# A change to a kernel

A Trainium2 kernel in Tile. Each change is traced through the code before it is run; then its result is given, and at the end why.

## The inputs

From the reference program:

~~~python
D_MODEL = 1024
BATCH = 1
SEQ = 128
DEPTH = 2
DEC_BATCH = 1
DEC_SEQ = 512
PAST_LEN = 128
GRID_W = 64
ROPE_BASE = 10000.0
EPS = 1e-6
Q_BLOCK = 128
H_A = 4
DK_A = 64
DV_A = 128
GATE_RANK = 16
GATE_TAU = 16.0
CHUNK = 64
W_A = H_A * DV_A
H_B = 8
Q_RANK = 384
KV_RANK = 256
NOPE_B = 64
ROPE_B = 32
V_B = 64
QK_B = NOPE_B + ROPE_B
W_B = H_B * V_B
H_C = 4
D_C = 64
W_C = H_C * 2 * D_C
D_FF = 4 * D_MODEL
N_BRANCH = 3
IN_WIDTHS = (H_A * DK_A, H_A * DK_A, W_A, W_A, 2 * GATE_RANK, Q_RANK, KV_RANK, ROPE_B, H_C * 2 * D_C, H_C * 2 * D_C, W_C, N_BRANCH * D_MODEL)
IN_COLS = sum(IN_WIDTHS)
kernel_name = 'hybrid_gla_mla_diff_prefix_dit_step'
~~~

The reference program's inputs, by name, type and shape:

~~~text
x_prompt: float32 [1, 128, 1024]
x_sample: float32 [1, 512, 1024]
state_gla: float32 [1, 2, 2, 4, 64, 128]
cache_mla_ckv: float32 [1, 2, 128, 256]
cache_mla_krope: float32 [1, 2, 128, 32]
cache_diff_k: float32 [1, 2, 128, 4, 2, 64]
cache_diff_v: float32 [1, 2, 128, 4, 128]
c: float32 [1, 1024]
c_ctx: float32 [1024]
w_mod: float32 [2, 1024, 6144]
b_mod: float32 [2, 6144]
g_norm1: float32 [2, 1024]
g_norm2: float32 [2, 1024]
w_in: float32 [2, 1024, 6848]
w_gla_a2: float32 [2, 2, 16, 256]
b_gla_a: float32 [2, 2, 256]
g_gla_out: float32 [2, 128]
g_mla_qa: float32 [2, 384]
g_mla_kva: float32 [2, 256]
w_mla_uq: float32 [2, 384, 768]
w_mla_uk: float32 [2, 256, 512]
w_mla_uv: float32 [2, 256, 512]
g_mla_q: float32 [2, 96]
g_mla_k: float32 [2, 96]
g_diff_q: float32 [2, 64]
g_diff_k: float32 [2, 64]
lam_qk: float32 [2, 4, 64]
g_diff_sub: float32 [2, 128]
w_o_gla: float32 [2, 512, 1024]
w_o_mla: float32 [2, 512, 1024]
w_o_diff: float32 [2, 512, 1024]
w_out: float32 [2, 1024, 1024]
w_mlp1: float32 [2, 1024, 4096]
w_mlp2: float32 [2, 4096, 1024]
~~~

## The kernel

This version passes the check below. Parts that the changes do not touch are left out, as marked.

~~~python
import math
from contextlib import ExitStack, contextmanager
import numpy as np
import concourse.bacc as bacc
import concourse.bass as bass
import concourse.tile as tile
from concourse import mybir
from concourse.bass_utils import run_bass_kernel_spmd
F32 = mybir.dt.float32
F32R = mybir.dt.float32r
I32 = mybir.dt.int32
U8 = mybir.dt.uint8
AF = mybir.ActivationFunctionType
ALU = mybir.AluOpType
AX = mybir.AxisListType
PSUM = bass.MemoryType.PSUM
DRAM = bass.MemoryType.DRAM
D = 1024
DEPTH = 2
NL = 512
NP = 128
T = NL + NP
EPS = 1e-6
GRID_W = 64
HALVES = ((0, 256), (256, 640))
PARTS = (((0, 256, 0),), ((256, 512, 0), (512, 640, 1)))
LEVELS = (64, 32, 16, 8, 4, 2)
VEC = 32
TAGS = {
# ... lines 30 to 33 left out
    "nlam": ("tab", 1), "ghalf": ("tab", 1), "gsub": ("tab", 1), "gqk": ("tab", 1),
    "x": ("x", 8), "sqacc": ("nrm", 1), "sqt": ("nrm", 2), "nt": ("nrm", 3),
    "ya": ("gla", 2), "yb": ("yb", 2), "yc": ("dif", 3), "pd0": ("dif", 4), "pd1": ("dif", 2), "gth": ("gth", 3),
    "qdn": ("lat", 5), "kvn": ("lat", 5), "junk": ("lat", 1), "ckvc": ("lat", 1), "latp": ("lat", 2),
    "latq": ("latT", 6), "latk": ("latT", 4),
    "gla_q": ("gla", 1), "gla_k": ("gla", 1), "gla_es": ("gla", 1), "gla_p": ("gla", 10), "gla_v": ("gla", 5),
# ... lines 40 to 45 left out
    "rt1_32": ("tab", 1), "rt2_32": ("tab", 1), "rt1_64": ("dif", 1), "rt2_64": ("dif", 1),
    "tabdq": ("dif", 1), "tabdk": ("dif", 1), "df_q": ("dif", 5), "df_k": ("dfr", 5), "df_v": ("dif", 10),
    "df_sq": ("dif", 1), "df_qh": ("dif", 2), "df_ql": ("dif", 2), "df_kh": ("dif", 2), "df_kl": ("dif", 2),
    "df_kc": ("dif", 2), "df_vc": ("dif", 2), "df_at": ("dif", 3), "df_pp0": ("dif", 1), "df_pp1": ("dif", 1),
    "df_atp": ("dif", 2), "df_ysq": ("dif", 1), "df_yn": ("dif", 2),
    "yin": ("mrg", 2), "yh": ("mrg", 4), "yl": ("mrg", 4), "th": ("mrg", 2), "mh": ("mo", 8), "ml": ("mo", 8),
    "xin": ("xin", 2), "mjunk": ("mj", 1), "mraw": ("st", 6), "mrow": ("st", 2), "uh": ("mlp", 8), "ul": ("mlp", 8), "relu": ("mlp", 3),
}
PSB = {"pm": {"condb": 1, "g": 4}, "pn": {"g": 8}, "pgla": {"g": 2, "go": 4, "gt": 2}, "patt": {"g": 3, "sc": 2, "y": 1}}
ROW = 448
class Net:
    def __init__(self, nc, tc, a):
        self.nc, self.tc, self.a = nc, tc, a
    def S(self, shape, dt, name):
        pool, bufs = TAGS[name] if name in TAGS else ("small", 2)
        return self.pools[pool].tile(list(shape), dt, name=name, tag=name, bufs=bufs)
    def P(self, shape, name):
        if name == "t":
            name = "g"
        return self.ps.tile(list(shape), F32, name=name, tag=name, bufs=PSB[self.psn][name])
    def load_w(self, src, shape, eng=None):
        nc = self.nc
        c = "wx"[self.turn % 2] if "w2" in self.open else "w"
        self.turn += 1
        raw = self.S(shape, F32, c + "raw")
        nc.sync.dma_start(raw, src)
        hi = self.S(shape, F32R, c + "hi")
        lo = self.S(shape, F32R, c + "lo")
        nc.scalar.copy(hi, raw)
        (eng or nc.vector).tensor_tensor(lo, raw, hi.bitcast(F32), op=ALU.subtract)
        return hi, lo
    def mm3(self, out, wh, wl, xh, xl, first, last):
        mm = self.nc.tensor.matmul
        mm(out, wh, xh, start=first, stop=False)
        mm(out, wh, xl, start=False, stop=False)
        mm(out, wl, xh, start=False, stop=last)
    def gemm(self, out, ws, hs, c0, c1):
        n = len(hs)
        for k in range(n):
            (wh, wl), (xh, xl) = ws[k], hs[k]
            self.mm3(out, wh, wl, xh[:, c0:c1], xl[:, c0:c1], k == 0, k == n - 1)
    def gemm_nat(self, out, ws, hs, t0):
        n = len(hs)
        for k in range(n):
            (wh, wl), (xh, xl) = ws[k], hs[k]
            self.mm3(out, xh[:, t0:t0 + 128], xl[:, t0:t0 + 128], wh, wl, k == 0, k == n - 1)
    def rsqrt(self, out, ss, inv_n, n):
        nc = self.nc
        v = self.S([128, n], F32, f"rq_v{n}")
        nc.vector.tensor_scalar(v, ss, inv_n, EPS, op0=ALU.mult, op1=ALU.add)
        t = self.S([128, n], F32, f"rq_t{n}")
        nc.vector.tensor_scalar(t.bitcast(I32), v.bitcast(I32), 1, None, op0=ALU.logical_shift_right)
        nc.vector.tensor_scalar(out.bitcast(I32), t.bitcast(I32), -1.0, float(0x5F3759DF), op0=ALU.mult, op1=ALU.add)
        for _ in range(3):
            nc.vector.tensor_tensor(t, out, out, op=ALU.mult)
            nc.vector.scalar_tensor_tensor(t, t, -0.5, v, op0=ALU.mult, op1=ALU.mult)
            nc.vector.scalar_tensor_tensor(out, t, 1.5, out, op0=ALU.add, op1=ALU.mult)
    def split(self, src, n_free, hi, lo):
        nc = self.nc
        nc.scalar.copy(hi, src)
        nc.vector.tensor_tensor(lo, src, hi.bitcast(F32), op=ALU.subtract)
    def fill(self, n):
        while n > 0 and self.fillq:
            if next(self.fillq[0], self) is self:
                self.fillq.pop(0)
            else:
                n -= 1
    @staticmethod
    def drain(g):
        for _ in g:
            pass
    def consts(self):
        nc, a = self.nc, self.a
        C = lambda shape, name, dt=F32: self.cst.tile(list(shape), dt, name=name)
        self.ident = C([128, 128], "ident")
# ... lines 121 to 125 left out
        self.one = C([128, 1], "one")
        nc.vector.memset(self.one, 1.0)
        self.modv = [C([128, 48, 2], f"modv{l}") for l in range(DEPTH)]
        self.moda = [C([128, 48, 2], f"moda{l}") for l in range(DEPTH)]
    def consts2(self):
        nc, a = self.nc, self.a
        C = lambda shape, name, dt=F32: self.cst.tile(list(shape), dt, name=name)
        self.tri = C([128, 128], "tri")
        nc.sync.dma_start(self.tri, a["tri"])
        self.mask = C([128, len(LEVELS), 128], "mask", U8)
        for i in range(len(LEVELS)):
            m = self.S([128, 128], F32, "maskf")
            nc.sync.dma_start(m, a["mask"][:, i])
            nc.vector.tensor_copy(self.mask[:, i], m)
        self.rope = C([128, 4, 192], "rope")
        nc.sync.dma_start(self.rope, a["rope"])
    def cond(self):
        nc = self.nc
        self.csil = self.cst.tile([128, 16], F32, name="csil")
        nc.sync.dma_start(self.csil, self.a["cond"])
        th = self.S([128, 16], F32, "cth")
        nc.scalar.activation(th, self.csil, AF.Tanh, scale=0.5)
        nc.vector.scalar_tensor_tensor(self.csil, th, 1.0, self.csil, op0=ALU.add, op1=ALU.mult)
        nc.vector.tensor_scalar(self.csil, self.csil, 0.5, None, op0=ALU.mult)
    def cond_rows(self):
        cb = self.P([128, 16, 128], "condb")
        for j in range(16):
            self.nc.tensor.matmul(cb[:, j], self.csil[:, j:j + 1].to_broadcast([128, 128]), self.ident)
        self.condb = cb.rearrange("p (s j) n -> p s (j n)", s=2)
    def mod_tile(self, l, i):
        nc = self.nc
        w = self.S([128, 1024], F32, "wraw")
        nc.sync.dma_start(w, self.a["wmod"][l, i])
        for s in range(2):
            junk = self.S([128, 1024], F32, "mjunk")
            nc.vector.tensor_tensor_reduce(
                out=junk, in0=w, in1=self.condb[:, s], scale=1.0, scalar=0.0,
                op0=ALU.mult, op1=ALU.add, accum_out=self.modv[l][:, i, s:s + 1])
        if i % 8 == 7:
            self.mod_fin(l, i - 7, 8)
    def mod_first(self):
        nc = self.nc
        for b, i0 in enumerate((8, 0, 12, 4)):
            p = self.P([128, 512], "g")
            for j in range(2):
                w = self.S([128, 4, 512], F32, "mraw")
                nc.sync.dma_start(w, self.a["wmods"][b, j])
                for k in range(4):
                    nc.tensor.matmul(p[0:2], self.csil[:, j * 4 + k::8], w[:, k],
                                     start=(j + k == 0), stop=(j + k == 4))
            row = self.S([2, 512], F32, "mrow")
            nc.scalar.copy(row, p[0:2])
            p = self.P([128, 4, 2], "g")
            for i in range(4):
                nc.tensor.transpose(p[:, i], row[:, i * 128:i * 128 + 128], self.ident[0:2, 0:2])
            nc.vector.tensor_copy(self.modv[0][:, i0:i0 + 4], p)
            self.mod_fin(0, i0, 4)
    def mod_fin(self, l, i0, n):
        nc = self.nc
        kind = i0 // 8
# ... lines 186 to 189 left out
        if kind in (1, 4):
# ... lines 191 to 194 left out
        if kind == 2:
            nc.vector.tensor_scalar(self.moda[l][:, sl], self.moda[l][:, sl], 0.5, None, op0=ALU.mult)
    def mod_some(self, n):
        for _ in range(n):
            if self.pending:
                self.mod_tile(*self.pending.pop(0))
    def stat_begin(self):
        self.sq = self.S([128, T], F32, "sqacc")
        self.sq_first = {0: True, 1: True}
    def stat_add(self, x, half):
        nc = self.nc
        c0, c1 = HALVES[half]
        if self.sq_first[half]:
            nc.scalar.activation(self.sq[:, c0:c1], x[:, c0:c1], AF.Square)
            self.sq_first[half] = False
            return
        t = self.S([128, 384], F32, "sqt")
        nc.scalar.activation(t[:, :c1 - c0], x[:, c0:c1], AF.Square)
        nc.vector.tensor_tensor(self.sq[:, c0:c1], self.sq[:, c0:c1], t[:, :c1 - c0], op=ALU.add)
    def norm(self, l, which, xs):
        nc = self.nc
        oa, ob = (8, 0) if which == 0 else (32, 24)
        hh = [self.S([128, T], F32R, "hh") for k in range(8)]
        hl = [self.S([128, T], F32R, "hl") for k in range(8)]
        for half, (c0, c1) in enumerate(HALVES):
            nt = (c1 - c0) // 128
            st = self.P([128, 512], "g")
            for i in range(nt):
                nc.tensor.matmul(st[:, i:i + 1], self.sq[:, c0 + i * 128:c0 + i * 128 + 128], self.one)
            r = self.S([128, nt], F32, f"nr{nt}")
            self.rsqrt(r, st[:, :nt], 1.0 / D, nt)
            bc = self.P([128, 512], "g")
            for i in range(nt):
                nc.tensor.matmul(bc[:, i * 128:i * 128 + 128], r[:, i:i + 1].to_broadcast([128, 128]), self.ident)
            for k in range(8):
                t = self.S([128, 384], F32, "nt")
                for p0, p1, s in PARTS[half]:
                    tp, sh = t[:, p0 - c0:p1 - c0], self.moda[l][:, ob + k, s:s + 1]
                    nc.vector.scalar_tensor_tensor(
                        tp, bc[:, p0 - c0:p1 - c0], self.moda[l][:, oa + k, s:s + 1], xs[k][:, p0:p1],
                        op0=ALU.mult, op1=ALU.mult)
                    nc.scalar.activation(hh[k][:, p0:p1], tp, AF.Identity, bias=sh)
                    nc.vector.scalar_tensor_tensor(
                        hl[k][:, p0:p1], tp, sh, hh[k][:, p0:p1].bitcast(F32), op0=ALU.add, op1=ALU.subtract)
        return list(zip(hh, hl))
    def tables(self, l):
        nc = self.nc
        row = self.S([128, ROW], F32, "rowb")
        nc.sync.dma_start(row, self.a["row"][l:l + 1].to_broadcast([128, ROW]))
        self.row = row
        self.tab = {}
        self.rope_tables((("mq", 128, 32, 128), ("mk", 160, 32, 128)))
        lp = row[:, 192:448].rearrange("p (a b c) -> p a b c", a=2, b=2)
        pr = self.S([128, 2, 64], F32, "lampr")
        nc.vector.tensor_tensor(pr, lp[:, :, 0], lp[:, :, 1], op=ALU.mult)
        ls = self.S([128, 2], F32, "lams")
        nc.vector.tensor_reduce(out=ls, in_=pr, axis=AX.X, op=ALU.add)
        nc.scalar.activation(ls, ls, AF.Exp)
        self.nlam = self.S([128, 1], F32, "nlam")
        lam_init = 0.8 - 0.6 * math.exp(-0.3 * l)
        nc.vector.scalar_tensor_tensor(
            self.nlam, ls[:, 1:2], -lam_init, ls[:, 0:1], op0=ALU.add, op1=ALU.subtract)
        self.lam_init = lam_init
    def rope_tables(self, which):
        nc = self.nc
        for nm, g0, n, o in which:
# ... lines 261 to 272 left out
    def rotate(self, out, x, tab, tt, grp, n, eng):
# ... lines 274 to 276 left out
        t2 = self.S([128, grp, n], F32, f"rt2_{n}")
        eng.tensor_tensor(t1, x, cs[:, tt, 0].unsqueeze(1).to_broadcast([128, grp, n]), op=ALU.mult)
        for b in range(2):
            for hf in range(2):
                i0 = hf * 2 * q + (1 - b) * q
                o0 = hf * 2 * q + b * q
                eng.tensor_tensor(
                    t2[:, :, o0:o0 + q], x[:, :, i0:i0 + q],
                    cs[:, tt, 1, o0:o0 + q].unsqueeze(1).to_broadcast([128, grp, q]), op=ALU.mult)
        eng.tensor_tensor(out, t1, t2, op=ALU.add)
    def proj_tail(self, l, h):
        nc = self.nc
        w = [self.load_w(self.a["wn2"][l, j], [128, 4, 192]) for j in range(2)]
        ws = [(w[k // 4][0][:, k % 4], w[k // 4][1][:, k % 4]) for k in range(8)]
        self.qdn = [self.S([128, 384], F32, "qdn") for t in range(5)]
        self.krn = self.S([128, 5, 32], F32, "krn")
        self.aan = self.S([128, 5, 33], F32, "aan")
        nc.vector.memset(self.aan[:, :, 32:33], 1.0)
        for tt in range(5):
            p = self.P([128, 512], "g")
            self.gemm_nat(p[:, :192], ws, h, tt * 128)
            nc.scalar.copy(self.qdn[tt][:, 256:384], p[:, 0:128])
            nc.vector.tensor_copy(self.krn[:, tt], p[:, 128:160])
            nc.vector.tensor_copy(self.aan[:, tt, 0:32], p[:, 160:192])
        nc.sync.dma_start(self.a["o_kr"][l], self.krn[:, 4])
    def proj_nat(self, l, idx, h, outs):
        nc = self.nc
        w = [self.load_w(self.a["wn"][l, idx, j], [128, 4, 256]) for j in range(2)]
        ws = [(w[k // 4][0][:, k % 4], w[k // 4][1][:, k % 4]) for k in range(8)]
        for tt in range(5):
            p = self.P([128, 512], "g")
            self.gemm_nat(p[:, :256], ws, h, tt * 128)
            nc.scalar.copy(outs[tt], p[:, :256])
            yield
    def gla_gates(self, l):
        nc = self.nc
# ... lines 313 to 326 left out
        nc.scalar.activation(e, e, AF.Ln, bias=1.0)
# ... lines 328 to 375 left out
        st = self.S([128, 4, 4, 128], F32, "gla_es")
        st = [st[:, c] for c in range(4)]
# ... lines 378 to 408 left out
        self.st = st
    def gla_chunk(self, l, c):
# ... lines 411 to 414 left out
        A = self.S([128, 4, 128], F32, "gla_A")
        def lv(ap, h):
            return ap.rearrange("p a (n u h) -> p a n u h", u=2, h=h)
# ... lines 418 to 458 left out
        sq = self.S([128, 4, 128], F32, "gla_o")
# ... lines 460 to 464 left out
        on = self.S([128, 4, 128], F32, "gla_o")
        nc.vector.tensor_tensor(on, o, r.unsqueeze(2).to_broadcast([128, 4, 128]), op=ALU.mult)
# ... lines 467 to 473 left out
    def gla_chunks(self, l):
        self.qz = {}
        for h in LEVELS:
            z = self.S([128, 4, 128], F32, f"gla_z{h}")
            zv = z.rearrange("p a (n u h) -> p a n u h", u=2, h=h)
            nc = self.nc
            nc.gpsimd.memset(zv[0:64, :, :, 0], 0.0)
            nc.gpsimd.memset(zv[64:128, :, :, 1], 0.0)
            self.qz[h] = z
        for c in range(5):
            self.gla_chunk(l, c)
            self.fill(FG)
    def mla_down(self, l, h):
        nc = self.nc
        self.kvn = [self.S([128, 256], F32, "kvn") for t in range(5)]
        self.drain(self.proj_nat(l, 2, h, self.kvn))
        self.drain(self.proj_nat(l, 3, h, [q[:, 0:256] for q in self.qdn]))
    def mla_latent(self, l):
        nc = self.nc
        ss = self.S([128, 3, 5], F32, "mla_ss")
        for tt in range(5):
            for i, (src, n) in enumerate(((self.qdn[tt], 384), (self.kvn[tt], 256), (self.krn[:, tt], 32))):
                j = self.S([128, 384], F32, "junk")
                nc.scalar.activation(j[:, :n], src, AF.Square, accum_out=ss[:, i, tt:tt + 1])
        self.sskr = self.S([128, 6], F32, "sskr")
        nc.vector.tensor_copy(self.sskr[:, 0:4], ss[:, 2, 0:4])
        nc.vector.tensor_copy(self.sskr[:, 5:6], ss[:, 2, 4:5])
        r = self.S([128, 2, 5], F32, "mla_r")
        self.rsqrt(r[:, 0], ss[:, 0], 1.0 / 384, 5)
        self.rsqrt(r[:, 1], ss[:, 1], 1.0 / 256, 5)
        for tt in range(5):
            nc.vector.tensor_scalar(self.qdn[tt], self.qdn[tt], r[:, 0, tt:tt + 1], None, op0=ALU.mult)
            nc.vector.tensor_scalar(self.kvn[tt], self.kvn[tt], r[:, 1, tt:tt + 1], None, op0=ALU.mult)
        self.qdT, self.ckvT = [], []
        cc = self.S([128, 2, 128], F32, "ckvc")
        nc.sync.dma_start(cc, self.a["ckvc"][l])
        for i in range(5):
            isq = i < 3
            src, f = (self.qdn, i) if isq else (self.kvn, i - 3)
            g = self.vec[:, l, (17 if isq else 20) + f:][:, 0:1]
            n = T if isq else T + 128
            hi = self.S([128, n], F32R, "latq" if isq else "latk")
            lo = self.S([128, n], F32R, "latq" if isq else "latk")
            p = self.P([128, 4, 128], "t")
            for tt in range(4):
                nc.tensor.transpose(p[:, tt], src[tt][:, f * 128:f * 128 + 128], self.ident)
            pv = p.rearrange("p a b -> p (a b)")
            nc.scalar.mul(hi[:, 0:512], pv, g)
            nc.vector.scalar_tensor_tensor(
                lo[:, 0:512], pv, g, hi[:, 0:512].bitcast(F32), op0=ALU.mult, op1=ALU.subtract)
            p = self.P([128, 4, 128], "t")
            nc.tensor.transpose(p[:, 0], src[4][:, f * 128:f * 128 + 128], self.ident)
            o0 = 512
            if not isq:
                self.split(cc[:, f], 128, hi[:, 512:640], lo[:, 512:640])
                o0 = 640
            f32 = self.S([128, 128], F32, "latp")
            nc.scalar.mul(f32, p[:, 0], g)
            self.split(f32, 128, hi[:, o0:o0 + 128], lo[:, o0:o0 + 128])
            if isq:
                self.qdT.append((hi, lo))
            else:
                self.ckvT.append((hi, lo))
                nc.sync.dma_start(self.a["o_ckv"][l, :, f], f32)
        self.krg = self.S([128, 6, 32], F32, "krg")
        krc = self.S([128, 32], F32, "krc")
        nc.sync.dma_start(krc, self.a["krc"][l])
        j = self.S([128, 384], F32, "junk")
        nc.scalar.activation(j[:, :32], krc, AF.Square, accum_out=self.sskr[:, 4:5])
        gk = self.row[:, 160:192]
        for tt in range(4):
            self.rotate(self.krg[:, tt:tt + 1], self.krn[:, tt:tt + 1], "mk", tt, 1, 32, nc.gpsimd)
        nc.gpsimd.tensor_tensor(self.krg[:, 4], krc, gk, op=ALU.mult)
        nc.gpsimd.tensor_tensor(self.krg[:, 5], self.krn[:, 4], gk, op=ALU.mult)
# ... lines 548 to 597 left out
    def mla_values(self, l, grp):
        nc = self.nc
        w = self.load_w(self.a["wuv"][l, grp], [128, 2, 256])
        ws = [(w[0][:, k], w[1][:, k]) for k in range(2)]
        self.vv = []
        for kt in range(6):
# ... lines 604 to 610 left out
            self.vv.append(v)
    def softmax(self, sc, rq, out, tag):
        nc = self.nc
        nm = self.S([128, 1], F32, f"sm_m")
        ax = AX.XY if len(sc.shape) == 3 else AX.X
        nc.vector.tensor_reduce(out=nm, in_=sc, axis=ax, op=ALU.max, negate=True)
        b = self.S([128, 1], F32, f"sm_b")
        nc.vector.tensor_tensor(b, nm, rq, op=ALU.mult)
        s = self.S([128, 1], F32, f"sm_s{tag}")
        nc.scalar.activation(out, sc, AF.Exp, bias=b, scale=rq, accum_out=s)
        return s
# ... lines 622 to 640 left out
        for i, src in enumerate((kn[4], kn[5], qn[4])):
# ... lines 642 to 688 left out
    def mla_prompt(self, grp, hd, stk, pp):
        nc = self.nc
        qh, ql, kh, kl = stk
        sc = self.P([128, 512], "t")
        self.mm3(sc[:, 0:128], qh[:, 512:640], ql[:, 512:640], kh[:, 640:768], kl[:, 640:768], True, True)
        s = self.softmax(sc[:, 0:128], self.up[grp][2][:, 4, hd:hd + 1], pp, 0)
        rs = self.S([128, 1], F32, "sm_r")
        nc.vector.reciprocal(rs, s)
        nc.vector.tensor_scalar(pp, pp, rs, None, op0=ALU.mult)
# ... lines 698 to 757 left out
    def diff_proj(self, l, ch, i, h):
        r = [self.S([128, 256], F32, f"df_{'qkv'[i]}") for t in range(5)]
        self.raw[ch, i] = r
        return self.proj_nat(l, 4 + ch * 3 + i, h, r)
# ... lines 762 to 861 left out
        at = self.S([128, 128], F32, "df_atp")
        nc.scalar.copy(at, p[:, 0:128])
        return at
    def diff_next(self, l, h):
        for i in (1, 0):
            yield from self.diff_proj(l, 1, i, h)
            self.diff_prep(l, 1, i)
        yield from self.diff_proj(l, 1, 2, h)
        self.nc.sync.dma_start(self.a["o_dv"][l, :, 256:512], self.raw[1, 2][4])
    def diff_attend(self, l, h):
# ... lines 872 to 874 left out
        def load(ch):
            kcs[ch] = self.S([128, 2, 128], F32, "df_kc")
            nc.sync.dma_start(kcs[ch], self.a["kdc"][l, :, ch * 2:ch * 2 + 2])
            vcs[ch] = self.S([128, 256], F32, "df_vc")
            nc.sync.dma_start(vcs[ch], self.a["vdc"][l, :, ch * 256:ch * 256 + 256])
        def head(ch, hd):
            stk[ch, hd] = self.diff_heads(self.raw[ch, 0], self.raw[ch, 1], hd, kcs[ch])
            s0[ch, hd] = self.S([128, 4], F32, "df_s0")
        def scores(ch, hd, qp):
            return self.diff_scores(hd, qp, stk[ch, hd], self.rqd[ch], s0[ch, hd])
# ... lines 885 to 888 left out
        for i, (ch, hd, qp) in enumerate(steps):
# ... lines 890 to 913 left out
            if hd == 1 and qp == 1:
# ... lines 915 to 918 left out
                for e in range(2):
                    nc.sync.dma_start(self.yd[2][:, ch * 2 + e], yc[e])
    def diff_mix(self, p0, p1, ss_, s0):
        nc = self.nc
        nc.vector.tensor_copy(s0, ss_[0])
        rt = self.S([128, 1], F32, "df_rt")
        nc.vector.reciprocal(rt, ss_[1])
        nc.vector.tensor_scalar(rt, rt, ss_[0], self.nlam, op0=ALU.mult, op1=ALU.mult)
        nc.vector.scalar_tensor_tensor(p0, p1, rt, p0, op0=ALU.mult, op1=ALU.add)
# ... lines 928 to 933 left out
        sq = self.S([128, 4, 128], F32, "df_ysq")
# ... lines 935 to 951 left out
    def gates(self, l, b, m, h):
        w = self.load_w(self.a["wfm"][l, 8 + b * 8 + m], [128, 8, 128])
        ws = [(w[0][:, k], w[1][:, k]) for k in range(8)]
        res = []
        for c0, c1 in HALVES:
            p = self.P([128, 512], "g")
            self.gemm(p[:, :c1 - c0], ws, h, c0, c1)
            res.append(p)
        return res
    def gates_early(self, l, b, h, ms):
        nc = self.nc
        for m in ms:
            self.early.add((b, m))
            w = self.load_w(self.a["wfm"][l, 8 + b * 8 + m], [128, 8, 128])
            ws = [(w[0][:, k], w[1][:, k]) for k in range(8)]
            for c0, c1 in HALVES:
                n = c1 - c0
                p = self.P([128, 512], "g")
                self.gemm(p[:, :n], ws, h, c0, c1)
                t = self.S([128, 384], F32, "gth")
                nc.scalar.activation(t[:, :n], p[:, :n], AF.Tanh, scale=0.5)
                nc.sync.dma_start(self.gd[b][:, m, c0:c1], t[:, :n])
                self.mid = c0 == 0
                yield
    def merge(self, l, b, h):
# ... lines 977 to 989 left out
        for m in range(8):
# ... lines 991 to 999 left out
            if b == 2:
                mh = self.S([128, T], F32R, "mh")
                ml = self.S([128, T], F32R, "ml")
                outs.append((mh, ml))
            for i, (c0, c1) in enumerate(HALVES):
                n = c1 - c0
                p = self.P([128, 512], "g")
                self.gemm(p[:, :n], ws, ys, c0, c1)
                nc.vector.scalar_tensor_tensor(t[:, c0:c1], t[:, c0:c1], 1.0, p[:, :n], op0=ALU.add, op1=ALU.mult)
                if b:
                    nc.gpsimd.tensor_tensor(mg[m][:, c0:c1], mg[m][:, c0:c1], t[:, c0:c1], op=ALU.add)
                if b == 2:
                    self.split(mg[m][:, c0:c1], n, mh[:, c0:c1], ml[:, c0:c1])
            self.mod_some(1)
        return outs
    def add_res(self, l, kind, m, half, p, src, dst):
        c0 = HALVES[half][0]
        for p0, p1, s in PARTS[half]:
            self.nc.vector.scalar_tensor_tensor(
                dst[:, p0:p1], p[:, p0 - c0:p1 - c0], self.moda[l][:, kind * 8 + m, s:s + 1], src[:, p0:p1],
                op0=ALU.mult, op1=ALU.add)
    def order(self, skew):
        out = [(m, i) for m in range(8 - skew) for i in range(2)]
        out += [(m, 0) for m in range(8 - skew, 8)] + [(m, 1) for m in range(8 - skew, 8)]
        return out
    def out_proj(self, l, ms, xsrc):
        self.stat_begin()
        xs = [self.S([128, T], F32, "x") for k in range(8)]
        wts, xin = {}, {}
        for m, i in self.order(2):
            if m not in wts:
                w = self.load_w(self.a["wout"][l, m], [128, 8, 128])
                wts[m] = [(w[0][:, k], w[1][:, k]) for k in range(8)]
                xin[m] = self.S([128, T], F32, "xin")
                self.nc.sync.dma_start(xin[m], xsrc(m))
            c0, c1 = HALVES[i]
            p = self.P([128, 512], "g")
            self.gemm(p[:, :c1 - c0], wts[m], ms, c0, c1)
            self.add_res(l, 2, m, i, p, xin[m], xs[m])
            self.stat_add(xs[m], i)
        return xs
    def mlp(self, l, xs, h, last):
        nc = self.nc
        for j in range(4):
            hid = []
            for i in range(8):
                w = self.load_w(self.a["w1"][l, j * 8 + i], [128, 8, 128])
                ws = [(w[0][:, k], w[1][:, k]) for k in range(8)]
                uh = self.S([128, T], F32R, "uh")
                ul = self.S([128, T], F32R, "ul")
                for c0, c1 in HALVES:
                    n = c1 - c0
                    p = self.P([128, 512], "g")
                    self.gemm(p[:, :n], ws, h, c0, c1)
                    r = self.S([128, 384], F32, "relu")
                    nc.scalar.activation(r[:, :n], p[:, :n], AF.Relu)
                    nc.scalar.activation(uh[:, c0:c1], r[:, :n], AF.Square)
                    nc.gpsimd.tensor_tensor(r[:, :n], r[:, :n], r[:, :n], op=ALU.mult)
                    nc.vector.tensor_tensor(ul[:, c0:c1], r[:, :n], uh[:, c0:c1].bitcast(F32), op=ALU.subtract)
                hid.append((uh, ul))
                self.mod_some(1)
            wts = {}
            if j == 3 and not last:
                self.stat_begin()
            for m, i in self.order(2 if j == 3 else 0):
                if m not in wts:
                    w = self.load_w(self.a["w2"][l, j, m], [128, 8, 128])
                    wts[m] = [(w[0][:, k], w[1][:, k]) for k in range(8)]
                c0, c1 = HALVES[i]
                p = self.P([128, 512], "g")
                self.gemm(p[:, :c1 - c0], wts[m], hid, c0, c1)
                self.add_res(l, 5, m, i, p, xs[m], xs[m])
                if i:
                    self.mod_some(1)
                if j == 3 and not last:
                    self.stat_add(xs[m], i)
                if j == 3:
                    dst = self.a["o_x"][:, m] if last else self.xs_dram[:, m]
                    nc.sync.dma_start(dst[:, c0:c1], xs[m][:, c0:c1])
    @contextmanager
    def pool(self, *names, side=None, space=None):
        with ExitStack() as st:
            kw = {} if space is None else {"space": space}
            for n in names:
                p = st.enter_context(self.tc.tile_pool(name=n, bufs=1, side=side, reuse_waits="tile", **kw))
                self.pools[n] = p
                self.open.add(n)
                st.callback(self.open.discard, n)
            yield p
    def psum(self, name):
        st = ExitStack()
        self.ps = st.enter_context(self.pool(name, space=PSUM))
        self.psn = name
        return st
    def run(self):
        nc, tc, a = self.nc, self.tc, self.a
        self.pools, self.open, self.turn = {}, set(), 0
        with ExitStack() as top:
            op = top.enter_context
            self.cst = op(tc.tile_pool(name="cst", bufs=1))
            dr = op(tc.tile_pool(name="dr", bufs=1, space=DRAM))
            op(self.pool("small", "tab", "w", "h"))
            self.xs_dram = dr.tile([128, 8, T], F32, name="xs_dram")
            self.gd = [dr.tile([128, 8, T], F32, name=f"gd{b}") for b in range(3)]
            self.yr = dr.tile([128, 4, T], F32, name="yr")
            self.yd = [dr.tile([128, 4, T], F32, name=f"yd{b}") for b in range(3)]
            self.consts()
            self.cond()
            w2, xp, nx = ExitStack(), ExitStack(), ExitStack()
            w2.enter_context(self.pool("w2", side="right"))
            xp.enter_context(self.pool("x"))
            nx.enter_context(self.pool("nrm", "st"))
            pm = self.psum("pn")
            xs = [self.S([128, T], F32, "x") for k in range(8)]
            self.stat_begin()
            for k in range(8):
                nc.sync.dma_start(xs[k], a["x"][:, k])
                for i in range(2):
                    self.stat_add(xs[k], i)
            self.mod_first()
            self.consts2()
            for l in range(DEPTH):
                h = self.norm(l, 0, xs)
                for st in (nx, xp, pm):
                    st.close()
                xs, xp, nx, pm, w2 = self.layer(l, h, w2)
            for st in (nx, xp, pm, w2):
                st.close()
    def layer(self, l, h, w2):
        nc, tc, a = self.nc, self.tc, self.a
        self.tables(l)
        self.ghalf = self.S([128, 1], F32, "ghalf")
        nc.vector.tensor_scalar(self.ghalf, self.vec[:, l, 16:17], 0.5, None, op0=ALU.mult)
        self.gsub = self.S([128, 1], F32, "gsub")
        nc.vector.tensor_scalar(self.gsub, self.vec[:, l, 24:25], 1.0 - self.lam_init, None, op0=ALU.mult)
        self.gqk = self.S([96, 1], F32, "gqk")
        nc.vector.tensor_tensor(self.gqk, self.vec[0:96, l, 22:23], self.vec[0:96, l, 23:24], op=ALU.mult)
# ... lines 1137 to 1140 left out
        lat.enter_context(self.pool("lat"))
        ps = self.psum("patt")
        self.fillq.append(self.gla_r(l, h, range(4)))
        self.fillq.append(self.gates_early(l, 0, h, range(8)))
        self.fillq.append(self.gates_early(l, 1, h, range(8)))
        self.fillq.append(self.gates_early(l, 2, h, range(8)))
        self.proj_tail(l, h)
        self.mla_down(l, h)
        self.fill(4)
        self.mla_latent(l)
        lat.close()
        w2.close()
        mla.enter_context(self.pool("yb", "att", "mla"))
        self.fill(1)
        self.drain(self.mla_keys(l, 0))
        self.fill(1)
        self.mla_values(l, 0)
        self.fill(2)
        self.mla_attend(l)
        for st in (mla, latT, ps):
# ... lines 1161 to 1175 left out
        for st in (gla, ps):
# ... lines 1177 to 1192 left out
        for st in (dif, ps, dfr):
            st.close()
        fl.close()
        pm = self.psum("pm" if l == 0 else "pn")
        w2 = ExitStack()
        xp, mo, nrm, xin, mrg = (ExitStack() for _ in range(5))
# ... lines 1199 to 1201 left out
        if self.pending:
            w2.enter_context(self.pool("mj", side="right"))
        xp.enter_context(self.pool("x"))
        mo.enter_context(self.pool("mo"))
        mrg.enter_context(self.pool("mrg"))
# ... lines 1207 to 1211 left out
        mrg.close()
        w2.enter_context(self.pool("w2", side="right"))
        nrm.enter_context(self.pool("nrm"))
        xin.enter_context(self.pool("xin"))
        xs = self.out_proj(l, ms, (lambda m: a["x"][:, m]) if l == 0 else (lambda m: self.xs_dram[:, m]))
        xin.close()
        h = self.norm(l, 1, xs)
        for st in (nrm, mo):
            st.close()
        nx = ExitStack()
        nx.enter_context(self.pool("nrm"))
        with self.pool("mlp"):
            self.mlp(l, xs, h, l + 1 == DEPTH)
        return xs, xp, nx, pm, w2
def _rope_tables():
    t = np.arange(NL)
    row, col = (t // GRID_W).astype(np.float32), (t % GRID_W).astype(np.float32)
    def tab(dim):
        nf = dim // 4
        inv = (np.float32(10000.0) ** (-np.arange(nf, dtype=np.float32) / np.float32(nf))).astype(np.float32)
        c, s = [], []
        for pos in (row, col):
            ang = (pos[:, None] * inv[None, :]).astype(np.float32)
            co, si = np.cos(ang).astype(np.float32), np.sin(ang).astype(np.float32)
            c += [co, co]
            s += [-si, si]
        return np.concatenate(c, 1), np.concatenate(s, 1)
    cd, sd = tab(64)
    cm, sm = tab(32)
    full = np.concatenate([cd, sd, cm, sm], 1)
    return np.ascontiguousarray(full.reshape(4, 128, 192).transpose(1, 0, 2))
def _level_masks():
    s, t = np.arange(128)[:, None], np.arange(128)[None, :]
    out = []
    for h in LEVELS[1:] + (1,):
        same = (s // (2 * h)) == (t // (2 * h))
        out.append(same if h == 1 else same & ((s // h) != (t // h)))
    return np.ascontiguousarray(np.stack(out, 1).astype(np.float32))
def _ktile(w, n):
    *b, k, m = w.shape
    return np.moveaxis(w.reshape(*b, k // 128, 128, m), -3, -2)
def _cols(w, n):
    *b, k, m = w.shape
    t = w.reshape(*b, k // 128, 128, m // n, n)
    nb = len(b)
    return np.ascontiguousarray(t.transpose(*range(nb), nb + 2, nb + 1, nb, nb + 3))
def _layout(i):
# ... lines 1259 to 1297 left out
    w2 = g["w_mlp2"].reshape(DEPTH, 4, 1024, D)
# ... lines 1299 to 1313 left out
    st = g["state_gla"][0]
# ... lines 1315 to 1319 left out
    d["vdc"] = np.ascontiguousarray(g["cache_diff_v"][0].reshape(DEPTH, 128, 512))
    d["ident"] = np.eye(128, dtype=f)
    d["tri"] = np.triu(np.full((128, 128), 1.0 / 16.0, f))
    d["mask"] = _level_masks()
    d["rope"] = _rope_tables()
    return d
FM, FG, FD, FE = 1, 3, 2, 0
TCKW = {}
_OUTS = {
    "o_x": (128, 8, T), "o_st": (DEPTH, 128, 4, 128), "o_ckv": (DEPTH, 128, 2, 128),
    "o_kr": (DEPTH, 128, 32), "o_dk": (DEPTH, 128, 512), "o_dv": (DEPTH, 128, 512),
}
def _build(nc, tc, a):
    Net(nc, tc, a).run()
def _unlayout(r):
    x = r["o_x"].transpose(1, 0, 2).reshape(D, T).T
    st = r["o_st"].reshape(DEPTH, 2, 64, 4, 128).transpose(0, 1, 3, 2, 4)[None]
    ckv = r["o_ckv"].transpose(0, 3, 2, 1).reshape(1, DEPTH, 128, 256)
    return (
        np.ascontiguousarray(x[NL:])[None], np.ascontiguousarray(x[:NL])[None], np.ascontiguousarray(st),
        np.ascontiguousarray(ckv), r["o_kr"][None], r["o_dk"].reshape(1, DEPTH, 128, 4, 2, 64),
        r["o_dv"].reshape(1, DEPTH, 128, 4, 128))
def kernel(**inputs):
    d = _layout(inputs)
    nc = bacc.Bacc("TRN2", target_bir_lowering=False, num_devices=1)
    a = {}
    for k, v in d.items():
        a[k] = nc.dram_tensor(k, v.shape, mybir.dt.from_np(v.dtype), kind="ExternalInput").ap()
    for k, s in _OUTS.items():
        a[k] = nc.dram_tensor(k, s, F32, kind="ExternalOutput").ap()
    with tile.TileContext(nc) as tc:
        _build(nc, tc, a)
    r = run_bass_kernel_spmd(nc, [d], core_ids=[0]).results[0]
    return _unlayout(r)
~~~

## The check

Each version is built for the chip and then run in the instruction-level simulator with its race detector on. The run must end, and the outputs must be finite and agree with the reference within bounds. A version can fail by a data race, a semaphore race, a deadlock, NaN or inf, wrong values, a read of memory that it has not written, or a refusal by the build. The simulator fills memory that was never written with NaN and refuses most reads of bytes that still belong to an earlier tile. Tile gives a tile its slot at its first write; tiles of one tag take their slots in the order in which the code first writes them, while other ready work may be reordered; a deadlock over slots is found when the kernel is built.

## Change 1, to the kernel above

~~~diff
--- before.py
+++ after.py
@@ -211,32 +211,31 @@
         t = self.S([128, 384], F32, "sqt")
         nc.scalar.activation(t[:, :c1 - c0], x[:, c0:c1], AF.Square)
         nc.vector.tensor_tensor(self.sq[:, c0:c1], self.sq[:, c0:c1], t[:, :c1 - c0], op=ALU.add)
-    def norm(self, l, which, xs):
+    def norm_begin(self):
+        self.h = [(self.S([128, T], F32R, "hh"), self.S([128, T], F32R, "hl")) for k in range(8)]
+    def norm(self, l, which, xs, half):
         nc = self.nc
         oa, ob = (8, 0) if which == 0 else (32, 24)
-        hh = [self.S([128, T], F32R, "hh") for k in range(8)]
-        hl = [self.S([128, T], F32R, "hl") for k in range(8)]
-        for half, (c0, c1) in enumerate(HALVES):
-            nt = (c1 - c0) // 128
-            st = self.P([128, 512], "g")
-            for i in range(nt):
-                nc.tensor.matmul(st[:, i:i + 1], self.sq[:, c0 + i * 128:c0 + i * 128 + 128], self.one)
-            r = self.S([128, nt], F32, f"nr{nt}")
-            self.rsqrt(r, st[:, :nt], 1.0 / D, nt)
-            bc = self.P([128, 512], "g")
-            for i in range(nt):
-                nc.tensor.matmul(bc[:, i * 128:i * 128 + 128], r[:, i:i + 1].to_broadcast([128, 128]), self.ident)
-            for k in range(8):
-                t = self.S([128, 384], F32, "nt")
-                for p0, p1, s in PARTS[half]:
-                    tp, sh = t[:, p0 - c0:p1 - c0], self.moda[l][:, ob + k, s:s + 1]
-                    nc.vector.scalar_tensor_tensor(
-                        tp, bc[:, p0 - c0:p1 - c0], self.moda[l][:, oa + k, s:s + 1], xs[k][:, p0:p1],
-                        op0=ALU.mult, op1=ALU.mult)
-                    nc.scalar.activation(hh[k][:, p0:p1], tp, AF.Identity, bias=sh)
-                    nc.vector.scalar_tensor_tensor(
-                        hl[k][:, p0:p1], tp, sh, hh[k][:, p0:p1].bitcast(F32), op0=ALU.add, op1=ALU.subtract)
-        return list(zip(hh, hl))
+        c0, c1 = HALVES[half]
+        nt = (c1 - c0) // 128
+        st = self.P([128, 512], "g")
+        for i in range(nt):
+            nc.tensor.matmul(st[:, i:i + 1], self.sq[:, c0 + i * 128:c0 + i * 128 + 128], self.one)
+        r = self.S([128, nt], F32, f"nr{nt}")
+        self.rsqrt(r, st[:, :nt], 1.0 / D, nt)
+        bc = self.P([128, 512], "g")
+        for i in range(nt):
+            nc.tensor.matmul(bc[:, i * 128:i * 128 + 128], r[:, i:i + 1].to_broadcast([128, 128]), self.ident)
+        for k in range(8):
+            t = self.S([128, 384], F32, "nt")
+            for p0, p1, s in PARTS[half]:
+                tp, sh = t[:, p0 - c0:p1 - c0], self.moda[l][:, ob + k, s:s + 1]
+                nc.vector.scalar_tensor_tensor(
+                    tp, bc[:, p0 - c0:p1 - c0], self.moda[l][:, oa + k, s:s + 1], xs[k][:, p0:p1],
+                    op0=ALU.mult, op1=ALU.mult)
+                nc.scalar.activation(self.h[k][0][:, p0:p1], tp, AF.Identity, bias=sh)
+                nc.vector.scalar_tensor_tensor(
+                    self.h[k][1][:, p0:p1], tp, sh, self.h[k][0][:, p0:p1].bitcast(F32), op0=ALU.add, op1=ALU.subtract)
     def tables(self, l):
         nc = self.nc
         row = self.S([128, ROW], F32, "rowb")
@@ -288,7 +287,6 @@
         nc = self.nc
         w = [self.load_w(self.a["wn2"][l, j], [128, 4, 192]) for j in range(2)]
         ws = [(w[k // 4][0][:, k % 4], w[k // 4][1][:, k % 4]) for k in range(8)]
-        self.qdn = [self.S([128, 384], F32, "qdn") for t in range(5)]
         self.krn = self.S([128, 5, 32], F32, "krn")
         self.aan = self.S([128, 5, 33], F32, "aan")
         nc.vector.memset(self.aan[:, :, 32:33], 1.0)
@@ -298,6 +296,7 @@
             nc.scalar.copy(self.qdn[tt][:, 256:384], p[:, 0:128])
             nc.vector.tensor_copy(self.krn[:, tt], p[:, 128:160])
             nc.vector.tensor_copy(self.aan[:, tt, 0:32], p[:, 160:192])
+            yield
         nc.sync.dma_start(self.a["o_kr"][l], self.krn[:, 4])
     def proj_nat(self, l, idx, h, outs):
         nc = self.nc
@@ -484,10 +483,15 @@
             self.gla_chunk(l, c)
             self.fill(FG)
     def mla_down(self, l, h):
-        nc = self.nc
+        self.qdn = [self.S([128, 384], F32, "qdn") for t in range(5)]
         self.kvn = [self.S([128, 256], F32, "kvn") for t in range(5)]
-        self.drain(self.proj_nat(l, 2, h, self.kvn))
-        self.drain(self.proj_nat(l, 3, h, [q[:, 0:256] for q in self.qdn]))
+        gens = [self.proj_tail(l, h), self.proj_nat(l, 2, h, self.kvn),
+                self.proj_nat(l, 3, h, [q[:, 0:256] for q in self.qdn])]
+        for g in gens:
+            for _ in range(2):
+                next(g)
+        for g in gens:
+            self.drain(g)
     def mla_latent(self, l):
         nc = self.nc
         ss = self.S([128, 3, 5], F32, "mla_ss")
@@ -1018,15 +1022,18 @@
             self.nc.vector.scalar_tensor_tensor(
                 dst[:, p0:p1], p[:, p0 - c0:p1 - c0], self.moda[l][:, kind * 8 + m, s:s + 1], src[:, p0:p1],
                 op0=ALU.mult, op1=ALU.add)
-    def order(self, skew):
-        out = [(m, i) for m in range(8 - skew) for i in range(2)]
-        out += [(m, 0) for m in range(8 - skew, 8)] + [(m, 1) for m in range(8 - skew, 8)]
-        return out
+    def order(self, head, tail):
+        out = [(m, i) for i in range(2) for m in range(head)]
+        out += [(m, i) for m in range(head, 8 - tail) for i in range(2)]
+        return out + [(m, i) for i in range(2) for m in range(8 - tail, 8)]
     def out_proj(self, l, ms, xsrc):
         self.stat_begin()
         xs = [self.S([128, T], F32, "x") for k in range(8)]
         wts, xin = {}, {}
-        for m, i in self.order(2):
+        self.norm_begin()
+        for m, i in self.order(0, SK[0]):
+            if (m, i) == (8 - SK[0], 1):
+                self.norm(l, 1, xs, 0)
             if m not in wts:
                 w = self.load_w(self.a["wout"][l, m], [128, 8, 128])
                 wts[m] = [(w[0][:, k], w[1][:, k]) for k in range(8)]
@@ -1037,31 +1044,36 @@
             self.gemm(p[:, :c1 - c0], wts[m], ms, c0, c1)
             self.add_res(l, 2, m, i, p, xin[m], xs[m])
             self.stat_add(xs[m], i)
+        self.norm(l, 1, xs, 1)
         return xs
     def mlp(self, l, xs, h, last):
         nc = self.nc
         for j in range(4):
-            hid = []
-            for i in range(8):
-                w = self.load_w(self.a["w1"][l, j * 8 + i], [128, 8, 128])
-                ws = [(w[0][:, k], w[1][:, k]) for k in range(8)]
-                uh = self.S([128, T], F32R, "uh")
-                ul = self.S([128, T], F32R, "ul")
-                for c0, c1 in HALVES:
-                    n = c1 - c0
-                    p = self.P([128, 512], "g")
-                    self.gemm(p[:, :n], ws, h, c0, c1)
-                    r = self.S([128, 384], F32, "relu")
-                    nc.scalar.activation(r[:, :n], p[:, :n], AF.Relu)
-                    nc.scalar.activation(uh[:, c0:c1], r[:, :n], AF.Square)
-                    nc.gpsimd.tensor_tensor(r[:, :n], r[:, :n], r[:, :n], op=ALU.mult)
-                    nc.vector.tensor_tensor(ul[:, c0:c1], r[:, :n], uh[:, c0:c1].bitcast(F32), op=ALU.subtract)
-                hid.append((uh, ul))
-                self.mod_some(1)
+            hid, wts = [None] * 8, {}
+            for i, half in self.order(SK[1] if j == 0 else 0, 0):
+                if i not in wts:
+                    w = self.load_w(self.a["w1"][l, j * 8 + i], [128, 8, 128])
+                    wts[i] = [(w[0][:, k], w[1][:, k]) for k in range(8)]
+                    hid[i] = (self.S([128, T], F32R, "uh"), self.S([128, T], F32R, "ul"))
+                uh, ul = hid[i]
+                c0, c1 = HALVES[half]
+                n = c1 - c0
+                p = self.P([128, 512], "g")
+                self.gemm(p[:, :n], wts[i], h, c0, c1)
+                r = self.S([128, 384], F32, "relu")
+                nc.scalar.activation(r[:, :n], p[:, :n], AF.Relu)
+                nc.scalar.activation(uh[:, c0:c1], r[:, :n], AF.Square)
+                nc.gpsimd.tensor_tensor(r[:, :n], r[:, :n], r[:, :n], op=ALU.mult)
+                nc.vector.tensor_tensor(ul[:, c0:c1], r[:, :n], uh[:, c0:c1].bitcast(F32), op=ALU.subtract)
+                if half:
+                    self.mod_some(1)
             wts = {}
             if j == 3 and not last:
                 self.stat_begin()
-            for m, i in self.order(2 if j == 3 else 0):
+                self.norm_begin()
+            for m, i in self.order(0, SK[2] if j == 3 and not last else 0):
+                if j == 3 and not last and (m, i) == (8 - SK[2], 1):
+                    self.norm(l + 1, 0, xs, 0)
                 if m not in wts:
                     w = self.load_w(self.a["w2"][l, j, m], [128, 8, 128])
                     wts[m] = [(w[0][:, k], w[1][:, k]) for k in range(8)]
@@ -1076,6 +1088,8 @@
                 if j == 3:
                     dst = self.a["o_x"][:, m] if last else self.xs_dram[:, m]
                     nc.sync.dma_start(dst[:, c0:c1], xs[m][:, c0:c1])
+        if not last:
+            self.norm(l + 1, 0, xs, 1)
     @contextmanager
     def pool(self, *names, side=None, space=None):
         with ExitStack() as st:
@@ -1118,11 +1132,13 @@
                     self.stat_add(xs[k], i)
             self.mod_first()
             self.consts2()
+            self.norm_begin()
+            for half in range(2):
+                self.norm(0, 0, xs, half)
             for l in range(DEPTH):
-                h = self.norm(l, 0, xs)
                 for st in (nx, xp, pm):
                     st.close()
-                xs, xp, nx, pm, w2 = self.layer(l, h, w2)
+                xp, nx, pm, w2 = self.layer(l, self.h, w2)
             for st in (nx, xp, pm, w2):
                 st.close()
     def layer(self, l, h, w2):
@@ -1144,7 +1160,6 @@
         self.fillq.append(self.gates_early(l, 0, h, range(8)))
         self.fillq.append(self.gates_early(l, 1, h, range(8)))
         self.fillq.append(self.gates_early(l, 2, h, range(8)))
-        self.proj_tail(l, h)
         self.mla_down(l, h)
         self.fill(4)
         self.mla_latent(l)
@@ -1215,14 +1230,13 @@
         xin.enter_context(self.pool("xin"))
         xs = self.out_proj(l, ms, (lambda m: a["x"][:, m]) if l == 0 else (lambda m: self.xs_dram[:, m]))
         xin.close()
-        h = self.norm(l, 1, xs)
         for st in (nrm, mo):
             st.close()
         nx = ExitStack()
         nx.enter_context(self.pool("nrm"))
         with self.pool("mlp"):
-            self.mlp(l, xs, h, l + 1 == DEPTH)
-        return xs, xp, nx, pm, w2
+            self.mlp(l, xs, self.h, l + 1 == DEPTH)
+        return xp, nx, pm, w2
 def _rope_tables():
     t = np.arange(NL)
     row, col = (t // GRID_W).astype(np.float32), (t % GRID_W).astype(np.float32)
@@ -1324,6 +1338,7 @@
     d["rope"] = _rope_tables()
     return d
 FM, FG, FD, FE = 1, 3, 2, 0
+SK = (4, 6, 4)
 TCKW = {}
 _OUTS = {
     "o_x": (128, 8, T), "o_st": (DEPTH, 128, 4, 128), "o_ckv": (DEPTH, 128, 2, 128),
~~~

### Trace

1. Hunks in order.
- `norm` becomes per-half, with `norm_begin` making eight `hh`/`hl` pairs in `self.h`. It touches tags `hh`, `hl`, `nt`, `nr2`, `nr3` and PSUM tag `g`.
- `proj_tail` loses the `qdn` allocation and gains a `yield` per trip, which makes it a generator.
- `mla_down` allocates `qdn` and `kvn`, advances three generators by two trips each, then drains each. It touches the weight tags and `g` in `patt` (3 slots).
- `order(skew)` becomes `order(head, tail)`.
- `out_proj` uses `order(0, SK[0])`, calls `norm(l, 1, xs, 0)` before item `(8 - SK[0], 1)`, and calls half 1 at the end. It touches tags `xin`, `x`, the weights, `g`, `sqacc`.
- `mlp` walks w1 with `order(SK[1], 0)` for j = 0. In j = 3, when not last, it runs half 0 of the next norm inside the w2 loop and half 1 after all.
- `run` and `layer` pass `self.h`; the separate `norm` and `proj_tail` calls go.
- `SK = (4, 6, 4)` is new; `TAGS` and `PSB` are unaltered.

2. `norm` by half. Half 0 has c0 = 0, c1 = 256, nt = 2; half 1 has 256 to 640, nt = 3. `hh[k][:, p0:p1]` is written by ScalarE, then read by VectorE for `hl`, as before. Together the parts 0–256, 256–512 and 512–640 cover T = 640, so both tiles are fully written after the two calls. `self.sq` half 0 comes only from `stat_add(x, 0)`, so half 0 needs exactly the eight half-0 additions. That data question closes by column range.

3. `proj_tail` as generator. `self.qdn[tt][:, 256:384]` now needs `qdn` beforehand; `mla_down` assigns it on its first line, before any `next(g)`. The trailing `nc.sync.dma_start(self.a["o_kr"][l], self.krn[:, 4])` runs when `drain` exhausts the generator. Columns 0:256 of `qdn` come from the third generator's `outs`. All of this precedes `mla_latent`.

4. `mla_down` weights. Does interleaving keep too many weight tiles live? Each generator loads two, and `w2` is open, so `c = "wx"[self.turn % 2]` puts one in `w` and one in `wx`. Before the first drain, three hi and three lo are live per letter. The counts for these tags stand in lines 30 to 33, left out. With fewer than three the third generator's first `g` would precede the first generator's later ones in tag order and block. This stays open and carries no weight.

5. `order` by hand. `order(0, 4)` gives (0,0),(0,1),…,(3,0),(3,1), then (4,0),(5,0),(6,0),(7,0), then (4,1),(5,1),(6,1),(7,1). All 16 items occur once. The old `order(2)` ended in (6,0),(7,0),(6,1),(7,1), so two rows at most were half-finished; now four are.

6. `out_proj` and `xin`. `xin[m] = self.S([128, T], F32, "xin")` with `"xin": ("xin", 2)`, so two slots. Each `xin[m]` is read by `self.add_res(l, 2, m, i, p, xin[m], xs[m])` for both i.
- Rows 0 to 3: `xin[0]` is released after (0,1), then `xin[2]` takes its slot, and so on. Fine.
- (4,0): `xin[4]` takes a slot when `xin[2]` is done. (5,0): `xin[5]` takes the other when `xin[3]` is done.
- (6,0): `xin[6]` needs a slot. Its DMA waits for the release of `xin[4]`, whose last reader is `add_res` of (4,1).
- (7,0): `xin[7]` likewise waits for (5,1).

7. Can (4,1) run early to free the slot? Tile may reorder ready work, and `add_res` of (4,1) needs only `xin[4]` and its own `p`. That `p` is a tile of tag `g`. In code order the `g` tiles are p(4,0), p(5,0), p(6,0), p(7,0), then `st` and `bc` of `norm(l, 1, xs, 0)`, then p(4,1), because the norm is called when `(m, i) == (8 - SK[0], 1)` = (4,1), ahead of `p = self.P([128, 512], "g")`. Tiles of one tag are first written in code order, so p(4,1) cannot be written before `st` is.

8. What does `st` need? Its first matmul reads `self.sq[:, c0 + i * 128:…]` for half 0. The last writer of those columns is `stat_add(xs[7], 0)`, which reads `xs[7][:, 0:256]`, written by `add_res` of (7,0), which reads `xin[7]`. `xin[6]` is also needed for its own term. The chain is:
- `xin[6]` DMA → release of `xin[4]` → `add_res` (4,1) → p(4,1) → after `st` → `sq` half 0 → `add_res` (6,0) → `xin[6]` DMA.
This is a closed cycle. PSUM slots do not enter: `pm` gives 4 and `pn` 8, and the cycle stands with any number, since it rests on the two `xin` slots, the order of tag `g`, and the data read by `st`. No left-out line holds any link.

9. Is there an escape in slot timing? A slot is taken at the first write, and the first write of `xin[6]` is its DMA, which is what waits. `xin` reads for (4,1) cannot be dropped: `src[:, p0:p1]` covers 256–640 of the same tile. `xin.close()` comes only after `out_proj`. The cycle is thus on every schedule and already in layer 0.

10. `mlp` w1, j = 0. `order(6, 0)` holds six weights, three per letter while `w2` is open; the counts are again left out. `uh`/`ul` have 8 slots each, enough for eight rows. Both halves of `hid` are complete before w2. `mod_some(1)` still runs eight times per j, now on half 1.

11. `mlp` j = 3. `norm(l + 1, 0, xs, 0)` comes before (4,1) and reads only columns 0–256 of `xs`, complete by (7,0). There is no `xin` here: `add_res(l, 5, m, i, p, xs[m], xs[m])` is in place, so this interleave has no such slot cycle apart from weights. `moda[1]` kinds 0 and 1 must be finished earlier; if layer 0's three merges all call `mod_some`, 24 calls there plus 48 + 8 by the end of the last w1 loop are 80, as many as the 96 tiles less the 16 of `mod_first`. The pending list itself is in left-out lines.

12. `self.h` rebinding. `mlp` receives the old list as `h`; `norm_begin` at j = 3 rebinds only after all w1 matmuls of j = 3 are written. `self.layer(l, self.h, w2)` takes the new one. Closed by Python binding.

13. Weighing. Steps 4 and 10 hang on left-out counts. Steps 6 to 8 give a certain cycle: four half-finished rows over two `xin` slots, with the norm's `g` tile between them and their release. Since scheduling happens at build, the build should stop on a slot deadlock before any value is computed.

Verdict before the run: it deadlocks (chance of passing: 4 in 100).

### Result

The version deadlocked.

~~~text
DeadlockException: Deadlock detected!
Tile whi_10909 (needed by I-10911, InstTensorCopy from kernel.py::74) is waiting for a slot of tag 'whi' (without tag= or offset=, a tile's tag is its name) of pool 'w' (bufs=3); all of that tag's slots are held by whi_10424, whi_10498, whi_10833.
Tile wraw_11089 (needed by I-11090, InstDMACopy from kernel.py::158) is waiting for a slot of tag 'wraw' (without tag= or offset=, a tile's tag is its name) of pool 'w' (bufs=2); all of that tag's slots are held by wraw_10907, wraw_10983.
Tile xin_10502 (needed by I-10503, InstDMACopy from kernel.py::1041) is waiting for a slot of tag 'xin' (without tag= or offset=, a tile's tag is its name) of pool 'xin' (bufs=2); all of that tag's slots are held by xin_10428, xin_10465.
Tile xraw_11021 (needed by I-11022, InstDMACopy from kernel.py::71) is waiting for a slot of tag 'xraw' (without tag= or offset=, a tile's tag is its name) of pool 'w2' (bufs=1); all of that tag's slots are held by xraw_10945.
Tile xhi_10947 (needed by I-10949, InstTensorCopy from kernel.py::74) is waiting for a slot of tag 'xhi' (without tag= or offset=, a tile's tag is its name) of pool 'w2' (bufs=3); all of that tag's slots are held by xhi_10461, xhi_10535, xhi_10871.
If the tiles on a line above must be live at the same time, raise bufs= for their tag or give some of them another tag.
  line 1365, in kernel: with tile.TileContext(nc) as tc:
~~~

## Trying a fix

Steps 6 to 8 found this. `xin_10502` is row 6's tile, and `xin_10428` and `xin_10465` are rows 4 and 5, holding both slots (`bufs=2`). A repair must release a residual after each half; per-item tiles do so and keep `SK[0]` at 4.

~~~diff
--- before.py
+++ after.py
@@ -1030,5 +1030,5 @@
         self.stat_begin()
         xs = [self.S([128, T], F32, "x") for k in range(8)]
-        wts, xin = {}, {}
+        wts = {}
         self.norm_begin()
         for m, i in self.order(0, SK[0]):
@@ -1038,10 +1038,10 @@
                 w = self.load_w(self.a["wout"][l, m], [128, 8, 128])
                 wts[m] = [(w[0][:, k], w[1][:, k]) for k in range(8)]
-                xin[m] = self.S([128, T], F32, "xin")
-                self.nc.sync.dma_start(xin[m], xsrc(m))
             c0, c1 = HALVES[i]
+            xin = self.S([128, T], F32, "xin")
+            self.nc.sync.dma_start(xin[:, c0:c1], xsrc(m)[:, c0:c1])
             p = self.P([128, 512], "g")
             self.gemm(p[:, :c1 - c0], wts[m], ms, c0, c1)
-            self.add_res(l, 2, m, i, p, xin[m], xs[m])
+            self.add_res(l, 2, m, i, p, xin, xs[m])
             self.stat_add(xs[m], i)
         self.norm(l, 1, xs, 1)
~~~

Each `xin` tile is now last read by its own item's `add_res`, which reads only the columns loaded, so two slots suffice and no space is added. Rows 4 to 7 hold two weights per letter, and six w1 rows hold three, which the message's `bufs=3` for `whi` and `xhi` covers. The low-part counts are left out but likely match. What remains is a second fault further on, in the w2 loop or layer 1, where none is apparent. Chance of passing: 88 in 100.

The patched version passed the check.

The run confirms that two `xin` slots suffice once each item has its own tile; it ran in the simulator, not on a chip. The patch cures the fault and keeps `SK = (4, 6, 4)`. It costs one more load per row: 16 loads, each of one half's columns, replace 8 loads of whole rows. "A repair must release a residual after each half" is too strong, since four slots would also hold rows 4 to 7, though no run shows whether SBUF has room for them. The forecast's low-part counts were a guess at left-out lines.

## Why change 1 failed

The rule is that a tile still to be read in the second half keeps its slot, so the slots must cover the rows that are open when something between the halves needs all eight rows and the second half's work is held behind it, as by the order of a shared tag. Here that is the early half-0 norm, whose `st` comes before p(4,1) in tag `g`. Before change 1, `order(2)` left only rows 6 and 7 half-finished, which matched the two slots, and the norm came after the loop.

On a chip. The build stops while the instructions are being ordered, so no program exists and nothing reaches a chip.

The trace in hindsight. The forecast of the trace was right. Steps 6 to 8 decided it, and they hold. Step 4 misnames the prefix: "one in `w` and one in `wx`" should read `w` or `x`, as `"wx"[self.turn % 2]` picks one letter. Steps 4 and 10 rested on left-out tag counts; the message prints 3 slots for each of the two high-part tags, which equals the three live per letter, and the `lo` counts stay unprinted. Step 11's pending list also rested on left-out lines. The patched version passed, so the check found no second fault behind the first.

To carry over. When a loop is reordered so that more rows stay half-finished, compare that number with the slots of every tile held from first half to second. Then check whether a tile of a shared tag, written between the halves, needs rows still waiting for a slot.
